# A change to a kernel

A Trainium2 kernel in raw Bass. Each change is traced through the code before it is run; then its result is given, and at the end why.

## The inputs

From the reference program:

~~~python
D_MODEL = 2048
BATCH = 1
SEQ = 512
DEPTH = 2
DEC_BATCH = 8
DEC_SEQ = 4
PAST_LEN = 2048
PAGE_SIZE = 128
N_META = 16
N_A_LAYERS = DEPTH // 2
N_B_LAYERS = DEPTH - N_A_LAYERS
GLA_HEADS = 4
GLA_KEY_DIM = D_MODEL // 2
GLA_VAL_DIM = D_MODEL
GLA_DK = GLA_KEY_DIM // GLA_HEADS
GLA_DV = GLA_VAL_DIM // GLA_HEADS
GATE_RANK = 16
GATE_LOGIT_NORM = 16.0
GLA_CHUNK = 64
GLA_IN_WIDTH = 2 * GLA_KEY_DIM + 2 * GLA_VAL_DIM + GATE_RANK
HEAD_DIM = 64
N_Q_HEADS = D_MODEL // HEAD_DIM
N_KV_HEADS = 8
GROUP = N_Q_HEADS // N_KV_HEADS
Q_WIDTH = N_Q_HEADS * HEAD_DIM
KV_WIDTH = N_KV_HEADS * HEAD_DIM
WINDOW = 128
BLOCK = 128
RMS_EPS = 1e-6
NEG_INF = -1e30
kernel_name = 'yoco_gla_swa_sink_step'
_drawn_inputs = setup_inputs
def setup_inputs(seed: int = 0) -> dict:
    key = jax.random.key(seed)
    ks = jax.random.split(key, 20)
    def nrm(k, shape, scale):
        return jax.random.normal(k, shape, jnp.float32) * scale
    win = min(WINDOW, PAST_LEN)
    return {
        'x_prompt': nrm(ks[0], (BATCH, SEQ, D_MODEL), 1.0),
        'x_sample': nrm(ks[1], (DEC_BATCH, DEC_SEQ, D_MODEL), 1.0),
        'state_gla': nrm(ks[2], (N_A_LAYERS, DEC_BATCH, GLA_HEADS, GLA_DK, GLA_DV), 1.0),
        'cache_k_win': nrm(ks[3], (DEC_BATCH, win, N_KV_HEADS, HEAD_DIM), 1.0),
        'cache_v_win': nrm(ks[4], (DEC_BATCH, win, N_KV_HEADS, HEAD_DIM), 1.0),
        'meta_tokens': nrm(ks[5], (N_META, D_MODEL), 1.0),
        'norm_a': 1.0 + nrm(ks[6], (N_A_LAYERS, D_MODEL), 0.02),
        'w_in_a': nrm(ks[7], (N_A_LAYERS, D_MODEL, GLA_IN_WIDTH), D_MODEL ** -0.5),
        'w_gk2_a': nrm(ks[8], (N_A_LAYERS, GATE_RANK, GLA_KEY_DIM), GATE_RANK ** -0.5),
        'b_gk2_a': nrm(ks[9], (N_A_LAYERS, GLA_KEY_DIM), 0.02),
        'onorm_a': 1.0 + nrm(ks[10], (N_A_LAYERS, GLA_DV), 0.02),
        'w_out_a': nrm(ks[11], (N_A_LAYERS, GLA_VAL_DIM, D_MODEL), GLA_VAL_DIM ** -0.5),
        'norm_kv': 1.0 + nrm(ks[12], (D_MODEL,), 0.02),
        'w_kv': nrm(ks[13], (D_MODEL, 2 * KV_WIDTH), D_MODEL ** -0.5),
        'norm_b': 1.0 + nrm(ks[14], (N_B_LAYERS, D_MODEL), 0.02),
        'w_in_b': nrm(ks[15], (N_B_LAYERS, D_MODEL, 2 * Q_WIDTH), D_MODEL ** -0.5),
        'sinks_b': nrm(ks[16], (N_B_LAYERS, N_Q_HEADS), 1.0),
        'w_out_b': nrm(ks[17], (N_B_LAYERS, Q_WIDTH, D_MODEL), Q_WIDTH ** -0.5),
        'norm_f': 1.0 + nrm(ks[18], (D_MODEL,), 0.02),
    }
def setup_inputs(seed=0):
    import zlib
    import numpy as np
    out = dict(_drawn_inputs(seed))
    spreads = {}
    factors = {'b_gk2_a': 6.489,
     'onorm_a': 5.239,
     'norm_kv': 2.926,
     'norm_b': 8.0,
     'sinks_b': 64.0,
     'norm_f': 8.055}
    for name, (base, spread) in spreads.items():
        noise = np.random.default_rng([zlib.crc32(name.encode()), seed]).standard_normal(out[name].shape)
        drawn = base * np.exp(spread * noise) if base else spread * noise
        out[name] = jnp.asarray(drawn.astype(out[name].dtype))
    for name, factor in factors.items():
        out[name] = (out[name] * factor).astype(out[name].dtype)
    return out
~~~

## The kernel

This version passes the check below. Parts that the changes do not touch are left out, as marked.

~~~python
import numpy as np
import concourse.bass as bass
from concourse import mybir
from contextlib import ExitStack
FP32 = mybir.dt.float32
FP16 = mybir.dt.float16
I32 = mybir.dt.int32
BF16 = mybir.dt.bfloat16
ALU = mybir.AluOpType
ACT = mybir.ActivationFunctionType
AX = mybir.AxisListType
P = 128
DM = 2048
NK = DM // P
# ... lines 15 to 18 left out
HALF = TOK // 2
LIVE = SEQ + SMP
HALF_B = LIVE // 2
NT = SEQ // P
# ... lines 23 to 31 left out
HD = 64
EPS = 1e-6
# ... lines 34 to 43 left out
KVP = OUT_A3 + NK
SWA = KVP + 8
OUT_B = SWA + 4 * KV
U_HEAD = 12
U_OUTA = U_HEAD * HEADS
U_KV = U_OUTA + NK
LOADS_KV = U_OUTA // 2 + 24
U_SWA = U_KV + 8
U_OUT = U_SWA + 4 * KV
MAGIC = 0x5F3759DF
# ... lines 54 to 56 left out
X_OA, X_KV, X_B, X_OUT = NK, 2 * NK, 3 * NK, 4 * NK
def first(x):
    return isinstance(x, int) and x == 0
def head_unit_at(h, j):
    k = j - 2
    return U_HEAD * h + j, U_HEAD // 2 * h + j // 2, USES * h + k + 1 + (0 if k < 7 else 1 if k == 7 else 2)
def kv_unit_at(j):
    return U_KV + j, LOADS_KV + j // 2, KVP + (j - 1 if j else -4)
def outa_shape(m):
    k0, tiles, base, n0 = (0, 2, OUT_A, 2 * m) if m < 8 else (8, 4, OUT_A2, 4 * (m - 8)) if m < 12 else (12, 4, OUT_A3, 4 * (m - 12))
# ... lines 67 to 71 left out
        done = OUT_A - 1 + m
    elif m < 10:
        done = OUT_A + 2 * (m - 1)
    elif m < 14:
        done = OUT_A2 + 4 * (m - 9)
    else:
        done = OUT_A3 + 4 * (m - 13)
    loads = U_OUTA // 2 + (2 * (m // 2 + 1) if m < 8 else 8 + 4 * ((m - 8) // 2 + 1)) - 1
    return U_OUTA + m, loads, done
def out_unit_at(i, j):
    return U_OUT + 4 * i + j, LOADS_KV + (U_OUT - U_KV) // 2 + 2 * i + j // 2, OUT_B + 4 * i + j - 1
# ... lines 83 to 85 left out
    parts, where, at = [], {}, 0
# ... lines 87 to 123 left out
    def __init__(self, sem, base=0):
        self.sem, self.base, self.n = sem, base, 0
# ... lines 126 to 131 left out
    def link(self, eng, ins):
        self.inc(ins)
        eng.wait_ge(self.sem, self.value)
def yoco_kernel(nc, I, OUTS):
    ctx = ExitStack()
    _, where = consts_array()
    with ctx:
        def sb(name, shape, dt=FP32):
            return ctx.enter_context(nc.sbuf_tensor(name, shape, dt))
        def sem(name):
            return ctx.enter_context(nc.semaphore(name))
        def sems(name, n):
            return [sem(f"{name}{k}") for k in range(n)]
        H = sb("H", [P, NK, TOK])
        O = sb("O", [P, NK, TOK])
        W = sb("W", [P, WR, NK, P])
        CST = sb("CST", [P, max(b for _, b in where.values())])
        ones = sb("ones", [P, P])
        RB = sb("RB", [P, TOK])
# ... lines 151 to 155 left out
        acc = sb("acc", [P, TOK])
        SCL = sb("SCL", [P, 4, 4])
# ... lines 158 to 161 left out
        out_fix = sb("out_fix", [P, 4])
# ... lines 163 to 166 left out
        ident = C("ident")
# ... lines 168 to 182 left out
        tn = junk[:, 0:3 * TOK].rearrange("p (a b) -> p a b", a=3)
        NV = take([P])
        nv_sq = take([3 * NK])
        diag = take([5, P])
# ... lines 187 to 216 left out
        xs = take([4, TOK])
        sqa = take([2, TOK])
# ... lines 219 to 223 left out
        to = take([4, TOK])
        top[0] = 0
        kdup = take([KV, TOK])
# ... lines 227 to 239 left out
        PP = [ctx.enter_context(nc.psum_tensor(f"PP{n}", [P, 2, 512], FP32)) for n in range(2)]
        BS = ctx.enter_context(nc.psum_tensor("BS", [P, 2, 512], FP32))
        B0, B1 = BS[:, 0, :], BS[:, 1, :]
        B2, B3 = [ctx.enter_context(nc.psum_tensor(f"B{n}", [P, 512], FP32)) for n in (2, 3)]
        x0T = nc.dram_tensor("x0T", (NK, P, TOK), FP32, kind="Internal").ap()
        x1T = nc.dram_tensor("x1T", (NK, P, TOK), FP32, kind="Internal").ap()
# ... lines 246 to 251 stand in the diff
        w_hi, w_ready = sem("w_hi"), sem("w_ready")
        o_summed, os_ready, os_done, os_step = sem("o_summed"), sem("os_ready"), sem("os_done"), sem("os_step")
        gs_ready, gs_done, gs_step = sem("gs_ready"), sem("gs_done"), sem("gs_step")
        t_even, t_odd = sem("t_even"), sem("t_odd")
        t_ready_x, x_hi, glr_step, gate_done = sem("t_ready_x"), sem("x_hi"), sem("glr_step"), sem("gate_done")
        wglr_in, gk2_in = sem("wglr_in"), sem("gk2_in")
        proj_done, pp_free = sem("proj_done"), sems("pp_free", 2)
        setup, sink_rows, passed, stage_step = sem("setup"), sem("sink_rows"), sem("passed"), sem("stage_step")
        vecs_done, vecs_kept = sem("vecs_done"), sem("vecs_kept")
        row_ss, rs_dve = sem("row_ss"), sem("rs_dve")
        diag_ready, bc_done, rb_ready = sem("diag_ready"), sem("bc_done"), sem("rb_ready")
        h_ready, x0_out, glr_kept = sem("h_ready"), sems("x0_out", 2), sem("glr_kept")
        th_ready, vtr_done, vn_kept = sem("th_ready"), sem("vtr_done"), sem("vn_kept")
# ... lines 265 to 278 left out
        xs_in, sq_a, acc_done, x1_out, acc_zero = (sems("xs_in", 4), sem("sq_a"), sem("acc_done"), sems("x1_out", 4),
                                                   sem("acc_zero"))
# ... lines 281 to 290 left out
        xg_ready, yt_done, y_kept, y_scaled, y_out = (sem("xg_ready"), sem("yt_done"),
                                                                sem("y_kept"), sem("y_scaled"), sem("y_out"))
        ds = bass.ds
        COLS = [slice(t * P, (t + 1) * P) for t in range(NT)] + [slice(SEQ, TOK)]
        WID = [P] * NT + [EXT]
        LIVE_COLS = COLS[0:NT] + [slice(SEQ, LIVE)]
        LIVE_WID = [P] * NT + [SMP]
        def halves(ap):
            return ap.rearrange("p (c n) -> p c n", c=2)
        def PV(k, half=HALF):
            return PP[k % 2][:, :, 0:half]
        def tile(buf, n):
            return buf[:, n, :] if isinstance(n, int) else buf[:, ds(n, 1), :].rearrange("p a n -> p (a n)")
        def bank4(b, w=P):
            return b[:, 0:4 * w].rearrange("p (a n) -> p a n", a=4)
# ... lines 306 to 318 left out
        def parts(buf, n):
            v = buf[:, n, :].bitcast(FP16)
            return v[:, 0:TOK], v[:, TOK:2 * TOK]
        def w_parts(b):
            v = W[:, 2 + b].rearrange("p k n -> p (k n)").bitcast(FP16)
            v = v.rearrange("p (s k n) -> p s k n", s=2, k=NK)
            return v[:, 0], v[:, 1]
        def unscale(j, kind=1):
            return SCL[:, j % 4, kind:kind + 1]
        def alone(eng):
            eng.sem_inc(passed, 1)
        ss_c, ms_c, lg_c, rs_c, nt_c = (small[:, 40 + 5 * k:45 + 5 * k] for k in range(5))
# ... lines 331 to 384 left out
        def _(pe):
# ... lines 386 to 396 left out
            def x_rows(t):
# ... lines 398 to 404 stand in the diff
            def block_sum(u, j, out, freed=None):
                pe.wait_ge(w_summed, u + 1)
                if freed is not None:
                    pe.wait_ge(pp_free[j % 2], freed)
                alone(pe)
                top_half = WSUM[:].bitcast(BF16)[:, 2 * (j % 2) + 1:2 * (j % 2) + 2]
                mm(out, ones[:].bitcast(BF16)[:, 1:2 * P:2], top_half, start=True, stop=True).then_inc(block_summed, 1)
# ... lines 412 to 418 left out
            mm(B3[:, 32:40], sx[0:KV, :], ident[0:KV, 0:KV], start=True, stop=True).then_inc(vecs_done, 1)
            x_rows(2)
            pe.wait_ge(vecs_kept, 2)
# ... lines 422 to 433 stand in the diff
                mm(B0[:, 0:1], ones[:], OS[:, 0:1], start=True, stop=True).then_inc(gs_done, 1)
            def low_rank():
# ... lines 436 to 450 left out
            def project(at, j, use, half, src, fresh=None, ks=(0, NK), after=None, cols=HALF):
                u = at[0]
                w_high, w_low = w_parts(j % 2)
                for k in range(*ks):
# ... lines 455 to 464 left out
                    for w, x, s_, e in ((w_high, high, k == 0, False), (w_high, low, False, False),
                                        (w_low, high, False, k == NK - 1)):
                        for c in range(2):
# ... lines 468 to 473 stand in the diff
                after = None
                if j < U_HEAD - 1 or more:
# ... lines 476 to 660 left out
            def head_step(i, h, totals=False):
                rec, proj = i is not None, h is not None
                def piece(n, parts):
                    a, b = n * (NK // parts), (n + 1) * (NK // parts)
                    if proj:
                        head_unit(h, a // NK, (a % NK, (b - 1) % NK + 1), True)
# ... lines 667 to 675 stand in the diff
                    elif rec:
# ... lines 677 to 718 left out
# ... lines 719 to 733 stand in the diff
# ... lines 734 to 822 left out
            def group_step(i, last=False):
                def piece(n, h):
                    if not last:
                        a = NK // 2 * (n % 2) + NK // 4 * h
                        group_piece(i, n // 2, a, a + NK // 4)
                    elif n < 6:
                        a = (0, 3, 6, 9, 12, 14, 16)[2 * (n % 3) + h:][:2]
                        group_piece(i, n // 3, *a)
                cache_keys(i)
                for n in range(8):
# ... lines 833 to 835 left out
                    piece(n, 1)
                    if 2 <= n < NB + 2:
# ... lines 838 to 843 stand in the diff
                group_step(i)
            group_step(KV - 1, True)
            def y_rows(i, j):
                n4 = 4 * i + j
                pe.wait_ge(xg_ready, n4 + 1)
                a, b = ((B0, B2), (B1, B3))[j % 2]
                if j >= 2 or j < 0 or not first(i):
                    pe.wait_ge(y_kept, 2 * (n4 - 1))
                for t in range(NT):
                    transpose(a[:, COLS[t]], xg[:, j % 2, COLS[t]])
                transpose(b[0:SMP, 0:P], xg[:, j % 2, SEQ:LIVE]).then_inc(yt_done, 1)
            pe.wait_ge(b_gated, (NT + GRP) * KV)
            def out_tiles(i, more=True):
                for j in range(4):
# ... lines 858 to 866 stand in the diff
            out_tiles(0)
            with pe.Fori(1, NK // 4 - 1) as i:
# ... lines 869 to 879 stand in the diff
            A = nc.scalar.activation
            act.wait_ge(setup, 1)
            for s, t in enumerate((NT, 0, 1, 2, 3)):
                n = WID[t]
                act.wait_ge(x_in[t], 16 if t < NT else 32)
                if s:
                    act.wait_ge(row_ss, s)
                A(junk[0:n, :], XR[0:n, t, :], ACT.Square, accum_out=ss_c[0:n, t:t + 1]).then_inc(row_ss, 1)
                if s == 3:
# ... lines 889 to 909 stand in the diff
                unit_high(at_fn(*base, j), j)
                if not last:
                    unit_sum(at_fn(*base, j + 1), j + 1)
            def prepare_high(at_fn, base, j):
                unit_high(at_fn(*base, j), j)
            def prepare_sum(at_fn, base, j):
                unit_sum(at_fn(*base, j), j)
            def x_high(buf, src, n, base, cols=TOK):
# ... lines 918 to 936 stand in the diff
            def low_rank_high():
                act.wait_ge(gs_step, 15)
                A(lr_parts[:, 0, :, 0:RANK], wglr, ACT.Copy, scale=out_fix[:, 0:1]).then_inc(lr_kept, 1)
# ... lines 940 to 954 left out
            def head_gate(h, j):
                after = None
                if j >= 2:
                    after = gate_done, 4 * h + j - 1
                elif not first(h):
                    after = vtr_done, 4 * h
                gate(tile(O, VT * h + j), TH, j, USES * h + j + 1, after)
# ... lines 962 to 1028 left out
            def head_step(i, h, split=False):
                rec = i is not None
                if rec:
# ... lines 1032 to 1041 stand in the diff
                        elif n == 5:
                            end_decay(i)
                        elif n == 7:
                            kd_keep(i)
# ... lines 1046 to 1055 stand in the diff
                        prepare_sum(head_unit_at, (h,), 6 + t // 2)
# ... lines 1057 to 1150 left out
            def root(n):
                act.wait_ge(n_dve, n + 2)
# ... lines 1153 to 1169 stand in the diff
                    A(halves(kdup[0:HD, 2 * j, :]), PV(j)[0:HD], ACT.Copy, scale=un).then_inc(th_ready, 1)
                    A(halves(kdup[HD:P, 2 * j, :]), PV(j)[0:HD], ACT.Copy, scale=un).then_inc(th_ready, 1)
                else:
# ... lines 1173 to 1178 stand in the diff
            nc.scalar.copy(kwx[0:SMP, :], B0[0:SMP, :]).then_inc(kw_kept, 1)
# ... lines 1180 to 1213 left out
            def group_step(i, last=False):
                act.wait_ge(kct_done, i + 1)
                nc.scalar.copy(kcat[:, :, 0:P], bank4(B0)).then_inc(kcat_ready, 1)
                for n in range(8):
# ... lines 1218 to 1228 left out
                    elif n in (1, 4):
# ... lines 1230 to 1235 stand in the diff
                A(wjunk[:, 0:2 * LIVE].rearrange("p (a n) -> p a n", a=2), o, ACT.Square,
# ... lines 1237 to 1243 left out
                group_step(i)
# ... lines 1245 to 1257 stand in the diff
                      scale=GV[:, ds(G_F + 4 * i + j, 1)]).then_inc(xg_ready, 1)
# ... lines 1259 to 1270 left out
        def _(dve):
            V = nc.vector
            TT, TS, STT = V.tensor_tensor, V.tensor_scalar, V.scalar_tensor_tensor
# ... lines 1274 to 1278 left out
            def newton(y, x, tmp, tally):
                tally.link(dve, TT(tmp, y, y, ALU.mult))
                tally.link(dve, TT(tmp, tmp, x, ALU.mult))
                tally.link(dve, TS(tmp, tmp, -0.5, 1.5, ALU.mult, ALU.add))
                tally.link(dve, TT(y, y, tmp, ALU.mult))
# ... lines 1284 to 1286 left out
            def x_rows(t, banks=(0, 1, 2, 3)):
                for b in banks:
                    dve.wait_ge(proj_done, 4 * t + b + 1)
                    V.tensor_copy(O[:, 4 * b:4 * b + 4, COLS[t]], bank4(PP[b // 2][:, b % 2, :])).then_inc(pp_free[b // 2], 1)
# ... lines 1291 to 1298 left out
            def scale_of(out, total, x, half, guess, factor, tally):
                tally.link(dve, TS(x, total, factor ** -2, 1e-36, ALU.mult, ALU.max))
                tally.link(dve, TS(half.bitcast(I32), x.bitcast(I32), 1, None, ALU.logical_shift_right))
                tally.link(dve, TS(guess.bitcast(I32), half.bitcast(I32), -1, MAGIC, ALU.mult, ALU.add))
                tally.link(dve, TS(out.bitcast(I32), guess.bitcast(I32), HI_EXP, None, ALU.bitwise_and))
# ... lines 1304 to 1310 stand in the diff
            scale_of(GS[:], B3[:, 64:67], step[:, 0, :], step[:, 1, :], step[:, 2, :], X_MAX, gt)
            gt.link(dve, V.reciprocal(undo[:, 0:3, 0], GS[:]))
            for k, f in ((1, 1.0), (2, 0.5), (3, 1 / 16)):
                gt.link(dve, TS(undo[:, 0:3, k], undo[:, 0:3, 0], f, None, ALU.mult))
# ... lines 1315 to 1330 stand in the diff
                dve.wait_ge(block_summed, u + 1)
                t = Tally(w_step, 6 * u)
                x, half, guess = (step[:, k, 0:1] for k in range(3))
                scale_of(SCL[:, j % 4, 0:1], total, x, half, guess, W_MAX, t)
                t.link(dve, V.reciprocal(x, SCL[:, j % 4, 0:1]))
                t.link(dve, TS(SCL[:, j % 4, 1:4], undo[:, norm, 1:4], x, None, ALU.mult))
            def unit_low(at, j, halves_=(0, 1)):
                for c in halves_:
                    ks = slice(c * NK // 2, (c + 1) * NK // 2)
                    high, low = w_parts(j % 2)
                    dve.wait_ge(w_hi, 2 * at[0] + c + 1)
                    STT(out=low[:, ks], in0=W[:, j % 2, ks], scalar=SCL[:, j % 4, 0:1], in1=high[:, ks], op0=ALU.mult,
                        op1=ALU.subtract).then_inc(w_ready, 1)
# ... lines 1344 to 1350 stand in the diff
            def x_tile(n):
                if n >= 3:
                    dve.wait_ge(h_ready, n - 2)
# ... lines 1354 to 1371 stand in the diff
            V.memset(attx, 0.0).then_inc(setup, 1)
# ... lines 1373 to 1393 left out
            def head_gate(h, j):
                gate(tile(O, VT * h + j), TH, j, (pp_free[j % 2], 8 + 7 * h + j // 2 + 1))
# ... lines 1396 to 1597 left out
            def head_step(i, h, split=False):
                rec = i is not None
                def prepare(j, part):
                    if part == 0:
                        unit_scale(head_unit_at(h, j), j, 3 if split and j == U_HEAD else 0)
                    unit_low(head_unit_at(h, j), j, (part,))
                if rec:
                    head_top(i)
# ... lines 1606 to 1615 stand in the diff
                    if rec:
# ... lines 1617 to 1642 left out
                def prepare(m, part):
                    unit_low(outa_unit_at(m), m, (part,))
# ... lines 1645 to 1698 left out
            for m in range(12, NK):
                outa_add(m, 0)
                unit_scale(outa_unit_at(m + 1), m + 1, 3 if m < NK - 1 else 1, B2[:, 300:301])
                for nn in range(1, 4):
# ... lines 1703 to 1714 stand in the diff
            def normed(g, n, base):
                dve.wait_ge(h_ready, base + n - 3)
# ... lines 1717 to 1720 left out
            for n in range(NK + 1):
                if n < NK:
# ... lines 1723 to 1747 stand in the diff
# ... lines 1748 to 1842 left out
            def group_step(i, last=False):
# ... lines 1844 to 1847 left out
                for n in range(8):
# ... lines 1849 to 1875 left out
                    if last and n == 5:
# ... lines 1877 to 1882 stand in the diff
# ... lines 1883 to 1886 left out
            def keep_rows(i, j):
                n4 = 4 * i + j
                dve.wait_ge(yt_done, n4 + 1)
                a, b = ((B0, B2), (B1, B3))[j % 2]
                V.tensor_copy(YR[:, 0:NT, ds(n4 * P, P)], bank4(a)).then_inc(y_kept, 1)
                V.tensor_copy(YR[0:SMP, NT, ds(n4 * P, P)], b[0:SMP, 0:P]).then_inc(y_kept, 1)
# ... lines 1893 to 1896 left out
            x, half, guess = (step[:, k, 0:1] for k in range(3))
            scale_of(out_fix[:, 1:2], B2[:, 0:1], x, half, guess, W_MAX, t)
# ... lines 1899 to 1914 stand in the diff
                    dve.wait_ge(xs_in[j], 16 * (i + 1))
                    if j >= 2 or not first(i):
# ... lines 1917 to 1923 stand in the diff
                out_tiles(i)
# ... lines 1925 to 1936 left out
        def _(pool):
# ... lines 1938 to 1952 left out
            def store_state(h, s):
# ... lines 1954 to 1956 left out
                G.dma_start(dst, S0[:, s % SR, :, :]).then_inc(s0_out[s % SR], 16)
# ... lines 1958 to 1972 stand in the diff
            pool.wait_ge(x0_out[1], 48)
# ... lines 1974 to 2025 left out
            def residual(base, src, dst, half, cols):
# ... lines 2027 to 2030 left out
                def body(i, more):
                    for j in range(4):
                        n = 4 * i + j
                        pool.wait_ge(pp_free[j % 2], 8 + half + 2 * i + j // 2 + 1)
                        if more and src is not None:
                            s_ = src[ds(n + 4, 1)].rearrange("a p n -> (a p) n")
                            alone(pool)
                            G.dma_start(xs[:, j, :], s_).then_inc(xs_in[j], 16)
                        if dst is not None:
# ... lines 2040 to 2052 stand in the diff
            residual(0, None, x1T, OUT_A3 // 2, TOK)
            pool.wait_ge(rb_ready, 2)
# ... lines 2055 to 2132 left out
def kernel(**inputs):
# ... lines 2134 to 2137 left out
    for name in _INS:
        a = np.ascontiguousarray(inputs[name])
        arrays[f"in_{name}"] = a
        ins[name] = nc.dram_tensor(f"in_{name}", a.shape, mybir.dt.from_np(a.dtype), kind="ExternalInput").ap()
    table, _ = consts_array()
    arrays["in_consts"] = table
    ins["consts"] = nc.dram_tensor("in_consts", table.shape, FP32, kind="ExternalInput").ap()
# ... lines 2145 to 2148 left out
~~~

## The check

Each version is built for the chip and then run in the instruction-level simulator with its race detector on. The run must end, and the outputs must be finite and agree with the reference within bounds. A version can fail by a data race, a semaphore race, a deadlock, NaN or inf, wrong values, a read of memory that it has not written, or a refusal by the build. The simulator fills memory that was never written with NaN and refuses most reads of bytes that still belong to an earlier tile. The race detector takes semaphore waits and drains, with what follows from them, as order. Queue order serves between TensorE's matmuls and transposes, except in the row-tile case below; on another engine it does not order a compute instruction's write after an earlier compute instruction's read, whatever the distance. It also counts as data races, when nothing orders them, two engines on one PSUM bank and 32-partition quadrant, reads included; two matmuls from different row tiles of one tiling mode into one bank and quadrant; and two Pool instructions in which different Q7 cores both read or both write the same 16 partitions, the cores being counted from each operand's start partition. A wait on an engine's compute instruction covers its earlier compute instructions. Most reads of SBUF or PSUM bytes last written under another tensor's name are refused, padding included.

## Change 1, to the kernel above

~~~diff
--- before.py
+++ after.py
@@ -246,6 +246,7 @@
         cst_in, x_in, vec_in = sem("cst_in"), sems("x_in", 5), sem("vec_in")
         id_in, xe_done, xe_kept = sem("id_in"), sem("xe_done"), sem("xe_kept")
         lr_summed, lr_kept = sem("lr_summed"), sem("lr_kept")
+        pair_half = sem("pair_half")
         w_staged = sems("w_staged", 2)
         oa_summed, oa_done, oa_step = sem("oa_summed"), sem("oa_done"), sem("oa_step")
         w_summed, block_summed, w_step = sem("w_summed"), sem("block_summed"), sem("w_step")
@@ -398,7 +399,7 @@
                 pe.wait_ge(x_in[t], 16)
                 for b in range(4):
                     if t:
-                        pe.wait_ge(pp_free[b // 2], 2 * (t - 1) + 2 if t == NT - 1 else 2 * (t - 1) + b % 2 + 1)
+                        pe.wait_ge(pp_free[b // 2], 2 * (t - 1) + b % 2 + 1)
                     for n in range(4 * b, 4 * b + 4):
                         last = transpose(PP[b // 2][:, b % 2, (n % 4) * P:(n % 4 + 1) * P], XR[:, t, n * P:(n + 1) * P])
                     last.then_inc(proj_done, 1)
@@ -422,12 +423,14 @@
             pe.wait_ge(gs_ready, 2)
             mm(B3[:, 64:67], ones[:], GS[:], start=True, stop=True).then_inc(gs_done, 1)
             x_rows(3)
-            block_sum(0, 0, B2[:, 0:1])
             pe.wait_ge(xe_kept, 2)
             pe.wait_ge(diag_ready, 5)
             for t in range(NT):
                 mm(B0[:, COLS[t]], ones[:], diag[:, t, :], start=True, stop=True)
             mm(B1[:, 0:EXT], ones[0:EXT, :], diag[0:EXT, NT, 0:EXT], start=True, stop=True).then_inc(bc_done, 1)
+            block_sum(0, 0, B2[:, 100:101])
+            pe.wait_ge(gs_step, 1)
+            block_sum(1, 1, B3[:, 100:101])
             def low_rank_total():
                 pe.wait_ge(lr_summed, 1)
                 pe.wait_ge(rb_ready, 1)
@@ -468,6 +471,31 @@
                             last = mm(PP[j % 2][:, c, 0:cols], w[:, k, :], x[:, c * cols:(c + 1) * cols], start=s_, stop=e)
                 if ks[1] == NK:
                     last.then_inc(proj_done, 1)
+            LAG = 3
+            def pair(at_fn, base, half, src, fresh, total, cols=HALF):
+                uses = at_fn(*base, 0), at_fn(*base, 1)
+                for s in range(NK + LAG):
+                    if s == 4:
+                        block_sum(at_fn(*base, 2)[0], 2, total)
+                    for j in range(2):
+                        k = s - LAG * j
+                        if not 0 <= k < NK:
+                            continue
+                        if k % (NK // 2) == 0:
+                            pe.wait_ge(w_ready, 2 * uses[j][0] + 1 + 2 * k // NK)
+                        if k == 0:
+                            pe.wait_ge(pp_free[j], 8 + half)
+                        if j == 0:
+                            pe.wait_ge(h_ready, fresh + k + 1)
+                        (w_high, w_low), (high, low) = w_parts(j), parts(src, k)
+                        for w, x, s_, e in ((w_high, high, k == 0, False), (w_high, low, False, False),
+                                            (w_low, high, False, k == NK - 1)):
+                            for c in range(2):
+                                last = mm(PP[j][:, c, 0:cols], w[:, k, :], x[:, c * cols:(c + 1) * cols], start=s_, stop=e)
+                        if k == NK - 1:
+                            last.then_inc(proj_done, 1)
+                        elif j == 0 and k == NK // 2 - 1:
+                            last.then_inc(pair_half, 1)
             def use_of(j):
                 return j if j < 8 else j + 2
             def head_unit(h, j, ks, more):
@@ -667,9 +695,12 @@
                     else:
                         outa_blocks(a // NK, a % NK, (b - 1) % NK + 1)
                 for n in range(8):
-                    piece(n, 2)
-                    if first(h) and n in (1, 5, 7):
-                        (low_rank_total, low_rank, low_rank_join)[n // 3]()
+                    if not first(h) or n > 3:
+                        piece(n, 2)
+                    elif n == 0:
+                        pair(head_unit_at, (0,), 0, H, 0, B3[:, 300:301])
+                    if first(h) and n in (3, 5, 7):
+                        (low_rank_total, low_rank, low_rank_join)[n // 2 - 1]()
                     if rec and n < 7:
                         scores(i, n)
                         n == 6 and scores(i, 7)
@@ -719,15 +750,19 @@
             head_step(HEADS - 1, None)
             for m in range(12, NK):
                 outa_blocks(m, 0, NK)
+            block_sum(U_KV + 1, 1, B3[:, 300:301])
             def mean_square():
-                for c, b in enumerate((B0, B1)):
-                    last = mm(b[:, 0:HALF], ones[:], acc[:, c * HALF:(c + 1) * HALF], start=True, stop=True)
+                for q, x in enumerate((acc[:], sqa[:, 0, :], sqa[:, 1, :])):
+                    pe.wait_ge(acc_done, NK - 2) if q == 0 else pe.wait_ge(sq_a, NK - 2 + q)
+                    for c, b in enumerate((B0, B1)):
+                        last = mm(b[:, 0:HALF], ones[:], x[:, c * HALF:(c + 1) * HALF], start=(q == 0), stop=(q == 2))
                 last.then_inc(ms_done, 1)
-            pe.wait_ge(acc_done, NK)
             mean_square()
             for j in range(8):
-                project(kv_unit_at(j), j, j, KVP // 2, O, fresh=X_KV if j == 0 else None,
-                        after=(U_KV + j + 1, 8 + KVP // 2 + (j + 1) // 2))
+                if j == 0:
+                    pair(lambda n: kv_unit_at(n), (), KVP // 2, O, X_KV, B2[:, 300:301])
+                elif j > 1:
+                    project(kv_unit_at(j), j, j, KVP // 2, O, after=(U_KV + j + 1, 8 + KVP // 2 + (j + 1) // 2))
                 if j >= 5:
                     v = j - 5
                     pe.wait_ge(pp_free[v % 2], 8 + KVP // 2 + (4 + v) // 2 + 1)
@@ -838,6 +873,8 @@
                         batch_pv(i, n - 2)
                     if 1 <= n < NB + 1:
                         batch_pt(i, n - 1)
+                    if last and n == 6:
+                        block_sum(U_OUT + 1, 1, PP[1][:, 1, 300:301], 8 + OUT_B // 2)
             for j in (2, 3):
                 group_piece(-1, j, 0, NK)
             with pe.Fori(0, KV - 1) as i:
@@ -858,9 +895,13 @@
                     after = None
                     if j < 3 or more:
                         after = out_unit_at(i, j + 1)[0], 8 + OUT_B // 2 + 2 * i + (j + 1) // 2
-                    project(out_unit_at(i, j), j, j, OUT_B // 2 + 2 * i, O, X_OUT if j == 0 and first(i) else None,
-                            after=after, cols=HALF_B)
-                    if j or not first(i):
+                    if first(i) and j == 0:
+                        pair(out_unit_at, (0,), OUT_B // 2, O, X_OUT, B3[:, 300:301], HALF_B)
+                    elif not first(i) or j > 1:
+                        project(out_unit_at(i, j), j, j, OUT_B // 2 + 2 * i, O, after=after, cols=HALF_B)
+                    if not first(i) or j > 1:
+                        if first(i) and j == 2:
+                            y_rows(0, 0)
                         y_rows(i, j - 1)
             pe.wait_ge(os_ready, 1)
             mm(B2[:, 0:1], ones[:], out_fix[:, 0:1], start=True, stop=True).then_inc(os_done, 1)
@@ -869,11 +910,13 @@
                 out_tiles(i)
             out_tiles(NK // 4 - 1, False)
             y_rows(NK // 4 - 1, 3)
-            pe.wait_ge(acc_done, 2 * NK)
-            pe.wait_ge(y_kept, 2 * NK)
+            pe.wait_ge(acc_done, 2 * NK - 4)
+            pe.wait_ge(sq_a, 2 * NK)
+            pe.wait_ge(y_kept, 2 * NK - 2)
             for t in range(NT + 1):
                 n = LIVE_WID[t]
-                last = mm(B0[0:n, 2 * t:2 * t + 2], acc[:, LIVE_COLS[t]], ones[:, 0:2], start=True, stop=True)
+                for q, x in enumerate((acc[:], sqa[:, 0, :], sqa[:, 1, :])):
+                    last = mm(B0[0:n, 2 * t:2 * t + 2], x[:, LIVE_COLS[t]], ones[:, 0:2], start=(q == 0), stop=(q == 2))
             last.then_inc(ms_done, 1)
         @block.scalar
         def _(act):
@@ -889,21 +932,27 @@
                     act.wait_ge(vecs_done, 1)
                     A(SK[:], B3[:, 0:32], ACT.Copy, scale=-1.0).then_inc(vecs_kept, 1)
                     A(SKR[:], B3[:, 32:40], ACT.Copy, scale=-1.0).then_inc(vecs_kept, 1)
-            for b in (2, 3):
-                act.wait_ge(proj_done, 4 * NT - 3 + b)
-                nc.scalar.copy(O[:, 4 * b:4 * b + 4, COLS[3]], bank4(PP[1][:, b % 2, :])).then_inc(pp_free[1], 1)
+            for t, b in ((2, 2), (2, 3), (3, 0), (3, 1), (3, 2), (3, 3)):
+                if (t, b) in ((2, 2), (3, 0)):
+                    act.wait_ge(pp_free[b // 2], 6 if b == 0 else 4)
+                act.wait_ge(proj_done, 4 * t + b + 1)
+                nc.scalar.copy(O[:, 4 * b:4 * b + 4, COLS[t]], bank4(PP[b // 2][:, b % 2, :])).then_inc(pp_free[b // 2], 1)
             def unit_sum(at, j):
                 act.wait_ge(w_staged[j % 2], 16 * (at[1] + 1))
                 if not (isinstance(at[0], int) and at[0] < 2):
                     act.wait_ge(block_summed, at[0] - 1)
+                elif at[0]:
+                    act.wait_ge(w_summed, 1)
                 alone(act)
                 x = W[:, j % 2].rearrange("p k n -> p (k n)")
                 A(wjunk, x, ACT.Square, accum_out=WSUM[:, j % 2:j % 2 + 1]).then_inc(w_summed, 1)
-            def unit_high(at, j):
+            def unit_high(at, j, cs=(0, 1), half=None):
                 act.wait_ge(w_step, 6 * at[0] + 4)
-                if not first(at[0]) and not (isinstance(at[0], int) and at[0] == 1):
+                if half is not None:
+                    act.wait_ge(pair_half, half)
+                elif not first(at[0]) and not (isinstance(at[0], int) and at[0] == 1):
                     act.wait_ge(proj_done, NK + at[2])
-                for c in range(2):
+                for c in cs:
                     ks = slice(c * NK // 2, (c + 1) * NK // 2)
                     A(w_parts(j % 2)[0][:, ks], W[:, j % 2, ks], ACT.Copy, scale=SCL[:, j % 4, 0:1]).then_inc(w_hi, 1)
             def prepare(at_fn, base, j, last=False):
@@ -918,19 +967,23 @@
                 act.wait_ge(t_ready_x, base - NK + n + 1)
                 A(parts(buf, n)[0][:, 0:cols], src, ACT.Copy).then_inc(x_hi, 1)
             unit_sum(head_unit_at(0, 0), 0)
+            unit_sum(head_unit_at(0, 1), 1)
             act.wait_ge(bc_done, 1)
             nc.scalar.copy(RB[:, 0:SEQ], B0[:])
             nc.scalar.copy(RB[:, SEQ:TOK], B1[:, 0:EXT]).then_inc(rb_ready, 1)
-            unit_high(head_unit_at(0, 0), 0)
+            unit_high(head_unit_at(0, 0), 0, (0,))
             for n in range(NK):
-                act.wait_ge((t_even, t_odd)[n % 2], n // 2 + 1)
+                act.wait_ge(t_even, n + 1)
                 A(parts(H, n)[0], tn[:, n % 3, :], ACT.Copy, scale=GV[:, G_A + n:G_A + n + 1]).then_inc(x_hi, 1)
-                if n == 1:
-                    unit_sum(head_unit_at(0, 1), 1)
-                if n == 10:
-                    unit_high(head_unit_at(0, 1), 1)
+                if n < 3:
+                    unit_high(head_unit_at(0, (n + 1) // 2), (n + 1) // 2, ((n + 1) % 2,))
+                if n == 7:
+                    unit_sum(head_unit_at(0, 2), 2)
+                if n == 13:
+                    unit_high(head_unit_at(0, 2), 2, (0,), 1)
+            unit_sum(head_unit_at(0, 3), 3)
             act.wait_ge(wglr_in, 16)
-            act.wait_ge(w_summed, 2)
+            act.wait_ge(w_summed, 4)
             A(wjunk[:, 0:NK * RANK].rearrange("p (a b) -> p a b", a=NK), wglr, ACT.Square, accum_out=OS[:, 0:1]).then_inc(lr_summed, 1)
             act.wait_ge(lr_summed, 1)
             act.wait_ge(x0_out[0], 16)
@@ -1032,10 +1085,11 @@
                     for l in range(4):
                         level_decay(i, l)
                 for n in range(8):
-                    if n in (1, 3, 5):
+                    if n in (1, 3, 5) and not (first(h) and n < 5):
                         prepare_sum(head_unit_at, (h,), n // 2 + 2)
                     if n == 1:
                         head_gate(h, 0)
+                        first(h) and head_gate(h, 1)
                     if rec:
                         if n < 3:
                             level_decay(i, n + 4)
@@ -1046,10 +1100,10 @@
                     if n == 7:
                         prepare_sum(head_unit_at, (h,), 5)
                     if n % 2 == 0 and not (first(h) and n == 0):
-                        prepare_high(head_unit_at, (h,), n // 2 + 1)
+                        unit_high(head_unit_at(h, n // 2 + 1), n // 2 + 1, (1,) if first(h) and n == 2 else (0, 1))
                     if first(h) and n in (2, 5, 7):
                         (low_rank_high, low_rank_keep, low_rank_out)[n // 3]()
-                    if n in (3, 5, 7):
+                    if n in (3, 5, 7) and not (first(h) and n == 3):
                         head_gate(h, n // 2)
                 for t in range(NT):
                     if t % 2:
@@ -1153,17 +1207,16 @@
                 A(RB[:], acc[:], ACT.Ln).then_inc(n_act, 1)
                 act.wait_ge(n_act, n + 1)
                 A(RB[:], RB[:], ACT.Exp, scale=-0.5).then_inc(n_act, 1)
+            unit_high(kv_unit_at(1), 1)
             root(0)
             for n in range(NK):
                 x_high(O, xs[:, n % 4, :], n, X_KV)
-                if n == 9:
-                    unit_high(kv_unit_at(1), 1)
-            for j in range(8):
-                if j:
-                    unit_high(kv_unit_at(j + 1), j + 1)
-                unit_sum(kv_unit_at(j + 2), j + 2)
-                for n in (2 * j, 2 * j + 1):
-                    x_high(H, xs[:, n % 4, :], n, X_B)
+                if n == 4:
+                    unit_sum(kv_unit_at(2), 2)
+                if n == 13:
+                    unit_high(kv_unit_at(2), 2, (0,), 2)
+            unit_sum(kv_unit_at(3), 3)
+            def kv_keep(j):
                 act.wait_ge(proj_done, NK + KVP + j + 1)
                 if j < 4:
                     un = unscale(j)[0:HD]
@@ -1173,6 +1226,17 @@
                     if j >= 6:
                         act.wait_ge(vtr_done, 4 * HEADS + j - 5)
                     A(halves(THb[:, j % 2, :]), PV(j), ACT.Copy, scale=unscale(j)).then_inc(pp_free[j % 2], 1)
+            kv_keep(0)
+            unit_high(kv_unit_at(2), 2, (1,))
+            kv_keep(1)
+            for j in range(8):
+                if j > 1:
+                    unit_high(kv_unit_at(j + 1), j + 1)
+                    unit_sum(kv_unit_at(j + 2), j + 2)
+                for n in (2 * j, 2 * j + 1):
+                    x_high(H, xs[:, n % 4, :], n, X_B)
+                if j > 1:
+                    kv_keep(j)
             act.wait_ge(kw_done, 1)
             nc.scalar.copy(kwin, B2[:]).then_inc(kw_kept, 1)
             act.wait_ge(kw_done, 2)
@@ -1230,6 +1294,8 @@
                         group_sum(i, n // 3 + 2)
                     elif n in (2, 5):
                         group_gate(i, n // 3)
+                    elif n == 6:
+                        unit_high(out_unit_at(0, 1), 1)
                 act.wait_ge(b_gated, (NT + GRP) * (i + 1))
                 act.wait_ge(w_summed, U_SWA + 4 * i + 8 if not last else U_OUT + 2)
                 o = O[:, ds(2 * i, 2), 0:LIVE]
@@ -1245,13 +1311,19 @@
             group_step(KV - 1, True)
             for n in range(NK):
                 x_high(O, to[:, n % 4, 0:LIVE], n, X_OUT, LIVE)
+                if n == 4:
+                    unit_sum(out_unit_at(0, 2), 2)
+                if n == 13:
+                    unit_high(out_unit_at(0, 2), 2, (0,), 3)
+            unit_sum(out_unit_at(0, 3), 3)
+            unit_high(out_unit_at(0, 2), 2, (1,))
             def out_tiles(i, more=True):
                 for j in range(4):
-                    if j < 3 or more:
+                    if not (first(i) and j < 2) and (j < 3 or more):
                         prepare(out_unit_at, (i,), j + 1, last=not more and j == 2)
                     act.wait_ge(pp_free[j % 2], 8 + OUT_B // 2 + 2 * i + j // 2 + 1)
                     if j >= 2 or not first(i):
-                        act.wait_ge(acc_done, NK + 4 * i + j - 1)
+                        act.wait_ge(acc_done, NK - 2 + 4 * i + j - 1)
                         act.wait_ge(yt_done, 4 * i + j - 1)
                     A(sqa[:, j % 2, 0:LIVE], x2[:, j % 2, 0:LIVE], ACT.Square).then_inc(sq_a, 1)
                     A(xg[:, j % 2, 0:LIVE], x2[:, j % 2, 0:LIVE], ACT.Copy,
@@ -1304,7 +1376,16 @@
             gt = Tally(gs_ready)
             gt.link(dve, TT(nv_sq, GV[:, 0:3 * NK], GV[:, 0:3 * NK], ALU.mult))
             gt.link(dve, V.tensor_reduce(GS[:], nv_sq.rearrange("p (a n) -> p a n", a=3), AX.X, ALU.add))
-            x_rows(2)
+            x_rows(2, (0, 1))
+            dve.wait_ge(row_ss, NT + 1)
+            c.link(dve, TS(ms_c, ss_c, 1.0 / DM, EPS, ALU.mult, ALU.add))
+            c.link(dve, TS(nt_c.bitcast(I32), ms_c.bitcast(I32), 1, None, ALU.logical_shift_right))
+            c.link(dve, TS(rs_c.bitcast(I32), nt_c.bitcast(I32), -1, MAGIC, ALU.mult, ALU.add))
+            for _ in range(3):
+                newton(rs_c, ms_c, nt_c, c)
+            dve.wait_ge(id_in, 16)
+            for t in range(NT + 1):
+                TS(diag[:, t, :], ident, rs_c[:, t:t + 1], None, ALU.mult).then_inc(diag_ready, 1)
             dve.wait_ge(vecs_kept, 2)
             dve.wait_ge(gs_done, 1)
             gt = Tally(gs_step)
@@ -1315,16 +1396,6 @@
             gt.link(dve, TT(GV[:, 0:3 * NK].rearrange("p (a n) -> p a n", a=3), GV[:, 0:3 * NK].rearrange(
                 "p (a n) -> p a n", a=3), GS[:].unsqueeze(2).broadcast_to([P, 3, NK]), ALU.mult))
             c.link(dve, TS(GV[:, G_O:G_O + VT], GV[:, G_O:G_O + VT], 0.5, None, ALU.mult))
-            x_rows(3, (0, 1))
-            dve.wait_ge(row_ss, NT + 1)
-            c.link(dve, TS(ms_c, ss_c, 1.0 / DM, EPS, ALU.mult, ALU.add))
-            c.link(dve, TS(nt_c.bitcast(I32), ms_c.bitcast(I32), 1, None, ALU.logical_shift_right))
-            c.link(dve, TS(rs_c.bitcast(I32), nt_c.bitcast(I32), -1, MAGIC, ALU.mult, ALU.add))
-            for _ in range(3):
-                newton(rs_c, ms_c, nt_c, c)
-            dve.wait_ge(id_in, 16)
-            for t in range(NT + 1):
-                TS(diag[:, t, :], ident, rs_c[:, t:t + 1], None, ALU.mult).then_inc(diag_ready, 1)
             def unit_scale(at, j, norm, total=None):
                 u = at[0]
                 total = PP[j % 2][:, 1, 300:301] if total is None else total
@@ -1344,7 +1415,8 @@
             def x_low(buf, src, n, base, cols=TOK):
                 dve.wait_ge(x_hi, base + n + 1)
                 TT(parts(buf, n)[1][:, 0:cols], src, parts(buf, n)[0][:, 0:cols], ALU.subtract).then_inc(h_ready, 1)
-            unit_scale(head_unit_at(0, 0), 0, 0, B2[:, 0:1])
+            for j in range(2):
+                unit_scale(head_unit_at(0, j), j, 0, (B2, B3)[j][:, 100:101])
             for b in range(2):
                 dve.wait_ge(pp_free[b], 8)
             dve.wait_ge(rb_ready, 1)
@@ -1354,18 +1426,19 @@
                 TT(tn[:, n % 3, :], O[:, n, :], RB[:], ALU.mult).then_inc(t_even, 1)
             x_tile(0)
             unit_low(head_unit_at(0, 0), 0, (0,))
+            x_tile(1)
             for n in range(NK):
-                if n + 1 < NK and n % 2:
+                if 0 < n < NK - 1:
                     x_tile(n + 1)
                 dve.wait_ge(x_hi, n + 1)
                 STT(out=parts(H, n)[1], in0=tn[:, n % 3, :], scalar=GV[:, G_A + n:G_A + n + 1], in1=parts(H, n)[0], op0=ALU.mult,
                     op1=ALU.subtract).then_inc(h_ready, 1)
-                if n == 4:
-                    unit_low(head_unit_at(0, 0), 0, (1,))
-                if n == 8:
-                    unit_scale(head_unit_at(0, 1), 1, 0)
-                if n in (13, 15):
-                    unit_low(head_unit_at(0, 1), 1, (n // 2 - 6,))
+                if n in (1, 2, 7):
+                    q = n if n < 7 else 3
+                    unit_low(head_unit_at(0, q // 2), q // 2, (q % 2,))
+                if n == 11:
+                    unit_scale(head_unit_at(0, 2), 2, 0, B3[:, 300:301])
+            unit_low(head_unit_at(0, 2), 2, (0,))
             dve.wait_ge(cst_in, 16)
             dve.wait_ge(h_ready, NK)
             V.memset(att[:, :, :].rearrange("p t n -> p (t n)"), 0.0)
@@ -1606,10 +1679,12 @@
                 for n in range(8):
                     if rec:
                         head_scores(i, n)
-                    if not (first(h) and n < 2):
+                    if not (first(h) and n < 4):
                         prepare(n // 2 + 1, n % 2)
-                    if first(h) and n in (2, 4):
-                        (low_rank_scale, low_rank_low)[n // 2 - 1]()
+                    elif n == 1:
+                        prepare(2, 1)
+                    if first(h) and n in (3, 4):
+                        (low_rank_scale, low_rank_low)[n - 3]()
                     if n % 2:
                         head_gate(h, n // 2)
                 for t in range(NT):
@@ -1703,12 +1778,14 @@
                     if nn < 3:
                         unit_low(outa_unit_at(m + 1), m + 1, (nn - 1,))
                     outa_add(m, nn)
+            unit_scale(kv_unit_at(1), 1, 1, B3[:, 300:301])
             dve.wait_ge(state_out, 16 * HEADS)
             dve.wait_ge(ms_done, 1)
             cn = Tally(n_dve)
             for c_, b in enumerate((B0, B1)):
                 cn.link(dve, TS(acc[:, c_ * HALF:(c_ + 1) * HALF], b[:, 0:HALF], 1.0 / DM, EPS, ALU.mult, ALU.add))
             cr = Tally(rs_dve, c.value)
+            unit_low(kv_unit_at(1), 1, (0,))
             dve.wait_ge(n_act, 2)
             newton(RB[:], acc[:], x2[:, 0, :], cr)
             V.tensor_copy(small[:, 66:67], eps_c).then_inc(rb_ready, 1)
@@ -1723,25 +1800,31 @@
                     normed(G_KV, n, X_KV)
                 if n:
                     x_low(O, xs[:, (n - 1) % 4, :], n - 1, X_KV)
-                if n == 8:
-                    unit_scale(kv_unit_at(1), 1, 1)
-                if n in (11, 13):
-                    unit_low(kv_unit_at(1), 1, (n // 2 - 5,))
+                if n == 5:
+                    unit_low(kv_unit_at(1), 1, (1,))
+                if n == 10:
+                    unit_scale(kv_unit_at(2), 2, 1, B2[:, 300:301])
+            unit_low(kv_unit_at(2), 2, (0,))
+            def kv_keep(j):
+                dve.wait_ge(th_ready, 2 * j + 2)
+                un = unscale(j)[HD:P]
+                TS(halves(kdup[0:HD, 2 * j + 1, :]), PV(j)[HD:P], un, None, ALU.mult)
+                TS(halves(kdup[HD:P, 2 * j + 1, :]), PV(j)[HD:P], un, None, ALU.mult).then_inc(pp_free[j % 2], 1)
+            kv_keep(0)
+            unit_low(kv_unit_at(2), 2, (1,))
+            kv_keep(1)
             for q in range(4):
                 dve.wait_ge(x1_out[q], 4 * 16)
             for j in range(8):
-                if j:
+                if j > 1:
                     unit_scale(kv_unit_at(j + 1), j + 1, 1 if j < 7 else 2)
                     unit_low(kv_unit_at(j + 1), j + 1)
                 for n in (2 * j, 2 * j + 1):
                     normed(G_B, n, X_B)
                 for n in (2 * j, 2 * j + 1):
                     x_low(H, xs[:, n % 4, :], n, X_B)
-                if j < 4:
-                    dve.wait_ge(th_ready, 2 * j + 2)
-                    un = unscale(j)[HD:P]
-                    TS(halves(kdup[0:HD, 2 * j + 1, :]), PV(j)[HD:P], un, None, ALU.mult)
-                    TS(halves(kdup[HD:P, 2 * j + 1, :]), PV(j)[HD:P], un, None, ALU.mult).then_inc(pp_free[j % 2], 1)
+                if 1 < j < 4:
+                    kv_keep(j)
                 elif j > 4:
                     v_keep(4 * HEADS, j - 5, Wn, Wx)
             dve.wait_ge(h_ready, X_OUT)
@@ -1877,6 +1960,9 @@
                         unit_gate(i, 1)
                         for k in range(3):
                             batch_late(i, k)
+                    if last and n == 7:
+                        unit_scale(out_unit_at(0, 1), 1, 2)
+                        unit_low(out_unit_at(0, 1), 1, (0,))
             for j in (2, 3):
                 group_scale(-1, j + 1)
                 for part in range(2):
@@ -1899,16 +1985,21 @@
             t.link(dve, V.reciprocal(out_fix[:, 2:3], out_fix[:, 1:2]))
             t.link(dve, TS(undo[:, 0, 1:4], undo[:, 0, 1:4], 0.0, out_fix[:, 2:3], ALU.mult, ALU.add))
             t.link(dve, TT(out_fix[:, 3:4], out_fix[:, 2:3], GS[:, 2:3], ALU.mult))
-            t.link(dve, TS(SCL[:, 0, 1:4], SCL[:, 0, 1:4], out_fix[:, 3:4], None, ALU.mult))
+            t.link(dve, TS(SCL[:, 0:2, 1:4], SCL[:, 0:2, 1:4], out_fix[:, 3:4], None, ALU.mult))
             for n in range(NK + 1):
                 if n < NK:
                     dve.wait_ge(h_ready, X_OUT + n - 3)
                     TS(to[:, n % 4, 0:LIVE], O[:, n, 0:LIVE], out_fix[:, 1:2], None, ALU.mult).then_inc(t_ready_x, 1)
                 if n:
                     x_low(O, to[:, (n - 1) % 4, 0:LIVE], n - 1, X_OUT, LIVE)
+                if n == 5:
+                    unit_low(out_unit_at(0, 1), 1, (1,))
+                if n == 10:
+                    unit_scale(out_unit_at(0, 2), 2, 0, B3[:, 300:301])
+            unit_low(out_unit_at(0, 2), 2, (0,))
             def out_tiles(i, more=True):
                 for j in range(4):
-                    if j < 3 or more:
+                    if not (first(i) and j < 2) and (j < 3 or more):
                         unit_scale(out_unit_at(i, j + 1), j + 1, 0)
                         unit_low(out_unit_at(i, j + 1), j + 1)
                     dve.wait_ge(proj_done, NK + OUT_B + 4 * i + j + 1)
@@ -1917,7 +2008,11 @@
                         dve.wait_ge(xg_ready, 4 * i + j - 1)
                     STT(out=halves(x2[:, j % 2, 0:LIVE]), in0=PV(j, HALF_B), scalar=unscale(j), in1=halves(xs[:, j, 0:LIVE]),
                         op0=ALU.mult, op1=ALU.add).then_inc(pp_free[j % 2], 1)
-                    if j or not first(i):
+                    if first(i) and j == 0:
+                        unit_low(out_unit_at(0, 2), 2, (1,))
+                    if not first(i) or j > 1:
+                        if first(i) and j == 2:
+                            keep_rows(0, 0)
                         keep_rows(i, j - 1)
             out_tiles(0)
             with dve.Fori(1, NK // 4 - 1) as i:
@@ -1958,15 +2053,9 @@
             for b in range(2):
                 pool.wait_ge(pp_free[b], 8)
             pool.wait_ge(xe_kept, 2)
-            pool.wait_ge(rb_ready, 1)
-            for n in range(1, NK, 2):
-                if n >= 3:
-                    pool.wait_ge(h_ready, n - 2)
-                G.tensor_tensor(tn[:, n % 3, :], O[:, n, :], RB[:], ALU.mult).then_inc(t_odd, 1)
-                if n % 4 == 3:
-                    m = n // 4
-                    alone(pool)
-                    G.dma_start(x0T[4 * m:4 * m + 4].rearrange("n p t -> p n t"), O[:, 4 * m:4 * m + 4, :]).then_inc(x0_out[m and 1], 16)
+            for m in range(NK // 4):
+                alone(pool)
+                G.dma_start(x0T[4 * m:4 * m + 4].rearrange("n p t -> p n t"), O[:, 4 * m:4 * m + 4, :]).then_inc(x0_out[m and 1], 16)
             for s in range(SR):
                 load_state(0, s)
             pool.wait_ge(x0_out[0], 16)
@@ -2040,13 +2129,16 @@
                             d_ = dst[ds(n, 1)].rearrange("a p n -> (a p) n") if more else dst[n]
                             alone(pool)
                             G.dma_start(d_, tile(H, n)).then_inc(x1_out[j], 16)
+                        if not more and j >= 2:
+                            continue
                         pool.wait_ge(sq_a, base + n + 1)
+                        done = base * (NK - 2) // NK + n
                         if j or not more or base:
-                            pool.wait_ge(acc_done, base + n) if not (isinstance(n, int) and base + n == 0) else None
+                            pool.wait_ge(acc_done, done) if not (isinstance(n, int) and done == 0) else None
                         else:
                             pool.wait_ge(acc_zero, 1)
                         G.tensor_tensor(acc[:, 0:cols], acc[:, 0:cols], sqa[:, j % 2, 0:cols], ALU.add).then_inc(acc_done, 1)
-                    pool.wait_ge(acc_done, base + 4 * i + 4)
+                    pool.wait_ge(acc_done, base * (NK - 2) // NK + 4 * i + (4 if more else 2))
                 with pool.Fori(0, NK // 4 - 1) as i:
                     body(i, True)
                 body(NK // 4 - 1, False)
~~~

### Trace

1. Inventory, in diff order.
   - New semaphore `pair_half`.
   - `x_rows` waits on PE. `block_sum` 0 and 1 move to B2[100] and B3[100].
   - New `pair`, which interleaves units 0 and 1 in PP[0] and PP[1]. PE `head_step` uses it.
   - `mean_square` adds `sqa` slots directly. The kv and out projections start with `pair`. Waits on `acc_done`, `sq_a` and `y_kept` change.
   - ACT takes six `x_rows` copies. `unit_high` gains half selection. Sums and highs move earlier, and `kv_keep` becomes a function.
   - DVE computes row scales earlier, makes all `tn` tiles, and moves scales and lows earlier.
   - Pool drops its tiles and skips the last two additions.

2. `x_rows`. DVE adds two to each `pp_free` at t=0 and t=1, then two to `pp_free[0]` at t=2, so they read 6 and 4. ACT waits for 4 before (2,2) and for 6 before (3,0), so increments from two engines never mix. Both end at 8. PE at t=3 waits for 5, 6, 5, 6, each meaning the same bank was emptied. ACT copies only after all Squares, and those need only loads and the `vecs_done` that PE gives before `x_rows(2)`. No cycle appears.

3. First totals. B2[100] is written after `xe_kept` 2. B3[100] shares a bank with DVE's read of `B3[:, 64:67]`; that read is the first linked step, and `pe.wait_ge(gs_step, 1)` covers it. DVE reaches `gs_step` needing only `vecs_kept` and `gs_done`, both met before PE's wait. `unit_sum` 1 rewrites `wjunk` behind `w_summed` 1.

4. DVE tile loop. `x_tile(0)` and `x_tile(1)` come first, then n=1 makes tile 2, n=7 makes tile 8 and n=14 makes tile 15. Tile n waits for `h_ready` n-2, the STT of tile n-3, which had waited for ACT's read of the same slot. `t_even` now counts every tile, matching `act.wait_ge(t_even, n + 1)`. Slot reuse is closed.

5. Weight halves of head 0. ACT issues 0/0, then at n=0 0/1, n=1 1/0, n=2 1/1; `w_hi` goes 1 to 4. DVE lows: 0/0, n=1 gives 0/1, n=2 gives 1/0, n=7 gives 1/1; `w_ready` 1 to 4 in unit order. PE wants 1 at s=0, 3 at s=3, 2 at s=8, 4 at s=11. All are supplied.

6. Can `block_sum` at s=4 block the pair? It needs `w_summed` 3, from ACT after tile 7. Tile 7 needs DVE and `h_ready` 5, not PE progress; the staging load's gate is not printed. DVE's scale at n=11 then sees `block_summed` 3. ACT at n=13 waits for `w_step` 16 and `pair_half` 1. PE gives the latter at k=7, needing `h_ready` 8. The cycle is absent.
   - `unit_high(2, (0,))` overwrites k 0 to 7 of w_parts(0), which PE finished by `pair_half`. The PSUM page of the Trainium skill has matmuls complete in program order, so that increment covers the earlier ones.
   - B3[300] is written after `w_ready` 3, hence after DVE read B3[100].

7. `wjunk` writes on ACT need ordering, since the queue alone is not order. `unit_sum` 2 waits for `block_summed` 1, yet `unit_high` of unit 1 already waited for `w_step` 10, which follows `w_summed` 2. `unit_sum` 3 comes after `w_step` 16, which follows `w_summed` 3. The low-rank Square waits for `w_summed` 4.

8. Head step 0. ACT n=1 does gates 0 and 1, needing the pair; n=2 does high 2/1 after `proj_done` 17. DVE n=1 does low 2/1, waiting for `w_hi` 6, which ACT reaches without DVE's gate. PE calls `low_rank_total` at n=3 after the pair; DVE scales at n=3, and ACT `low_rank_high` waits at n=2 for `gs_step` 15. PE n=4 starts unit 2 with `w_ready` 5 and sums unit 3, whose `unit_sum` is done. DVE n=4 uses that total. Sums 4 and 5 remain at n=5 and n=7. Every unit is prepared once.

9. `x0T` stores. Pool waits for `pp_free` 8 twice and `xe_kept`, so O is complete. Counts stay 16 and 48, and ACT still waits for `x0_out[0]` before O tiles 0 to 3 are overwritten.

10. Accumulator counts. Pool adds 14 tiles per phase. In phase one, tile n waits for n. In phase two, 16*14//16 = 14, so the wait is 14+n. ACT's reuse of `sqa` for tile n waits for 14+n-1, the addition of tile n-2; for n=15 that is 28, the last one. PE waits for 14 then `sq_a` 15 and 16, and at the end for 28 and 32. Slots 0 and 1 hold tiles 14 and 15. In each bank the flags are start at q=0 and stop at q=2, so the three terms add up. The x1T store stands before `continue`.

11. kv phase. `unit_sum` of kv 1 must precede PE's new sum; the old code called `unit_high` of kv 1 with no nearby sum, so it is already made in the outa part. DVE scales kv 1, ACT highs it before `root(0)`, DVE lows half 0, then waits for `n_act`. ACT's high needs only `w_step` and `proj_done`, so no loop. `pair_half` becomes 2. `kv_keep(0)` and `kv_keep(1)` come in the same order on both engines, th_ready 2 and 4, and free PP before units 2 and 3. `unit_high(2, (1,))` waits for kv 0's completion.

12. Out phase. PE sums out 1 at n=6 after `pp_free[1]` reaches 8 + OUT_B // 2. DVE scales it at n=7 with norm 2, and `SCL[:, 0:2, 1:4]` gets the same correction as unit 0. ACT's `unit_high` at n=6 waits for DVE's n=7. Does DVE's earlier part of n=7 need ACT's n=7? Those batch lines are left out; the printed PE stages run to `NB + 2`, with ACT's share unseen. This stays open. The new `elif` is presumed inside the last-step branch, whose head is also unseen.

13. Late rows. `y_rows(0, 0)` moves to j=2; DVE keeps rows 0 and 1 there too, and ACT's `yt_done` 1 at j=2 is met after PE's project 2. That project needs low 2/1, which DVE does after j=0's STT. The final B0 write waits for `y_kept` 30, tile 14, the last B0 user; tile 15 sits in B1 and B3.

14. Weighing. No printed line yields a fault. The riskiest new access is the overwrite of half a weight tile during the pair, closed by `act.wait_ge(pair_half, half)`. What remains is a possible deadlock in the unseen last group step, or an unseen loader order. The forecast is a pass.

Verdict before the run: it passes the check (chance of passing: 72 in 100).

### Result

The version passed the check. It also gave the right result on a Trainium2 chip.

## Why change 1 passed

A near version failed with a semaphore race:

~~~text
SemaphoreRace: Activation (I-10840) increments semaphore 140:pp_free1 from 4 to 5 and is not ordered after PE (I-571)'s wait for it >= 4, which can be met by DVE (I-12757) (incremented it to 4) and also by this update: on hardware the wait may pass after either.
~~~

From that version to this one (the hunks that bear on the fault; 5 others are left out):

~~~diff
--- before.py
+++ after.py
@@ -933,4 +934,6 @@
                     A(SKR[:], B3[:, 32:40], ACT.Copy, scale=-1.0).then_inc(vecs_kept, 1)
             for t, b in ((2, 2), (2, 3), (3, 0), (3, 1), (3, 2), (3, 3)):
+                if (t, b) in ((2, 2), (3, 0)):
+                    act.wait_ge(pp_free[b // 2], 6 if b == 0 else 4)
                 act.wait_ge(proj_done, 4 * t + b + 1)
                 nc.scalar.copy(O[:, 4 * b:4 * b + 4, COLS[t]], bank4(PP[b // 2][:, b % 2, :])).then_inc(pp_free[b // 2], 1)
~~~

The fragile place is the hand-over of `pp_free` from DVE to ACT inside the row transposes. PE at t=2 waits for `2 * (t - 1) + b % 2 + 1`: 3 for b=2, then 4 for b=3. DVE's copies of t=0 and t=1 bring `pp_free[1]` to 4. ACT's (2,2) copy needs `proj_done` 11, which PE gives before its wait for 4, so `proj_done` alone lets ACT increment while that wait is open.

The near version had `proj_done` alone there. Its message has ACT raising pp_free1 from 4 to 5, unordered after PE's wait for 4, which DVE or ACT could meet. The PE wait is likely t=2, b=3. If ACT came first, PE could overwrite a bank DVE had not emptied (that interleaving was not run).

`act.wait_ge(pp_free[b // 2], 6 if b == 0 else 4)` makes ACT's first increment follow DVE's last: 4 on `pp_free[1]`, 6 on `pp_free[0]`. The (3,0) case has the same shape: PE's b=1 wait for 6 follows `proj_done` 13.

The kernel before the change had PE wait for 6 on both banks at t=3, ahead of ACT's increments. The rule behind the message: a wait must not be meetable by another increment that is ordered neither after the wait nor after the increments the wait counted.

The trace in hindsight. The forecast was right. Step 2 decided it: ACT's waits for 4 and 6 follow DVE's last increments, and t=3 waits of 5, 6, 5, 6 and the end value 8 recount correctly. It listed only t=3, though the near version's exposed wait is likely the 4 at t=2.

Step 2 is false in saying that the Squares "need only loads and the `vecs_done`": ACT also passes `act.wait_ge(setup, 1)` before them. That wait is the same in the kernel before the change, and the pass shows that it closes no cycle.

Step 3 is false in "needing only `vecs_kept` and `gs_done`": DVE now also passes `row_ss` NT + 1 and `id_in` 16 before that link. PE has already waited for `diag_ready` 5, so both are met and the conclusion stands.

Step 11's earlier sum of kv 1 was inferred from left-out lines. Step 12's open doubt over the last group step, and step 6's unprinted staging gate, are settled as no deadlock by the pass.

To carry over. When the increments of one semaphore pass from one engine to another, check each wait still pending at the hand-over that counts only the old engine's increments: the new engine's first increment must follow either that wait or the old engine's increments that the wait counts, since a data-ready wait alone may give neither order.
